# A change to a kernel

A Trainium2 kernel in Tile. Each change is traced through the code before it is run; then its result is given, and at the end why.

## The inputs

From the reference program:

~~~python
D_MODEL = 2048
BATCH = 1
SEQ = 512
DEPTH = 2
HEAD_DIM = 128
H_FOX = 6
H_DSA = 6
H_MEM = 4
D_FOX = H_FOX * HEAD_DIM
D_DSA = H_DSA * HEAD_DIM
D_MEMG = H_MEM * HEAD_DIM
D_MIX = D_FOX + D_DSA + D_MEMG
IDX_HEADS = 16
IDX_DIM = 64
INDEX_TOPK = 256
N_MEM = 256
Q_BLOCK = 128
ROPE_THETA = 10000.0
LN_EPS = 1e-5
ALPHA = (2 * DEPTH) ** 0.25
BETA = (8 * DEPTH) ** -0.25
NEG = -1e30
SPLITS = (
    D_FOX, D_FOX, D_FOX, D_FOX, H_FOX,
    D_DSA, D_DSA, D_DSA, D_DSA,
    IDX_HEADS * IDX_DIM, IDX_DIM, IDX_HEADS,
    D_MEMG, D_MEMG,
)
N_IN = sum(SPLITS)
kernel_name = "hybrid_fox_dsa_memory_deepnorm"
_drawn_inputs = setup_inputs
def setup_inputs(seed: int = 0) -> dict:
    key = jax.random.key(seed)
    ks = jax.random.split(key, 8)
    x = jax.random.normal(ks[0], (BATCH, SEQ, D_MODEL), jnp.float32)
    mem = jax.random.normal(ks[1], (BATCH, N_MEM, D_MODEL), jnp.float32)
    w_in = jax.random.normal(ks[2], (DEPTH, D_MODEL, N_IN), jnp.float32) * D_MODEL ** -0.5
    b_forget = 3.0 + 0.5 * jax.random.normal(ks[3], (DEPTH, H_FOX), jnp.float32)
    w_mem_kv = jax.random.normal(ks[4], (DEPTH, D_MODEL, 2 * D_MEMG), jnp.float32) * D_MODEL ** -0.5
    w_out = jax.random.normal(ks[5], (DEPTH, D_MIX, D_MODEL), jnp.float32) * (D_MIX ** -0.5) * BETA
    ln_gain = 1.0 + 0.05 * jax.random.normal(ks[6], (DEPTH, D_MODEL), jnp.float32)
    ln_bias = 0.02 * jax.random.normal(ks[7], (DEPTH, D_MODEL), jnp.float32)
    return {"x": x, "mem": mem, "w_in": w_in, "b_forget": b_forget, "w_mem_kv": w_mem_kv,
            "w_out": w_out, "ln_gain": ln_gain, "ln_bias": ln_bias}
def setup_inputs(seed=0):
    import zlib
    import numpy as np
    out = dict(_drawn_inputs(seed))
    spreads = {}
    factors = {'mem': 3.724, 'b_forget': 22.944, 'w_mem_kv': 3.653}
    for name, (base, spread) in spreads.items():
        noise = np.random.default_rng([zlib.crc32(name.encode()), seed]).standard_normal(out[name].shape)
        drawn = base * np.exp(spread * noise) if base else spread * noise
        out[name] = __import__('jax').numpy.asarray(drawn.astype(out[name].dtype))
    for name, factor in factors.items():
        out[name] = (out[name] * factor).astype(out[name].dtype)
    return out
~~~

## The kernel

This version passes the check below. Parts that the changes do not touch are left out, as marked.

~~~python
import math
from contextlib import ExitStack
import numpy as np
import concourse.bass as bass
import concourse.tile as tile
from concourse import mybir
from concourse._compat import with_exitstack
from concourse.masks import make_identity
F32 = mybir.dt.float32
F32R = mybir.dt.float32r
AF = mybir.ActivationFunctionType
ALU = mybir.AluOpType
AX = mybir.AxisListType
P = 128
DM = 2048
SEQ = 512
NMEM = 256
DEPTH = 2
KT = DM // P
HD = 128
H_FOX, H_DSA, H_MEM = 6, 6, 4
NH = H_FOX + H_DSA + H_MEM
IDX_HEADS, IDX_DIM = 16, 64
TOPK = 128
THETA = 10000.0
LN_EPS = 1e-5
ALPHA = (2 * DEPTH) ** 0.25
NEG = -1e30
TAKEN = -3e38
SCALE = HD ** -0.5
FQ, FK, FV, FG, FL = 0, 768, 1536, 2304, 3072
DQ, DK, DV, DG = 3078, 3846, 4614, 5382
IQ, IK, IW, MQ, MG = 6150, 7174, 7238, 7254, 7766
PACK = {0: (0, 0, 128), 1: (1, 0, 256), 2: (0, 128, 384), 3: (2, 0, 512)}
BANK_W = (512, 256, 512)
PT_PACK = {0: (0, 0), 1: (1, 0), 3: (1, 384), 2: (2, 0)}
PT_W = (512, 512, 256)
HEADS = (("f", 0), ("f", 4), ("f", 5), ("f", 1), ("d", 0), ("d", 1), ("f", 2), ("d", 2), ("d", 3),
         ("f", 3), ("d", 4), ("d", 5))
EARLY = 4
HEAD_CHUNKS = ([(c, h) for h in range(EARLY, H_FOX) for c in ("fq", "fk")]
               + [(c, h) for h in range(H_DSA) for c in ("dq", "dk")])
def head_number(key):
    return key[1] + {"f": 0, "d": H_FOX, "m": H_FOX + H_DSA}[key[0]]
OUT_GROUPS = ((12, 13, 14, 15), *(tuple(head_number(k) for k in HEADS[i:i + 4]) for i in (0, 4, 8)))
ORDER = [n for g in OUT_GROUPS for n in g]
PRODUCTS = {
    "P1": ("a", "A11", (0, 0), ((0, 0, 1), (0, 1, -1))),
    "P7": ("a", "S3", "T3", ((1, 1, -1),)),
    "Q4": ("a", "A22", "T4", ((1, 0, 1),)),
    "P2": ("b", "A12", (1, 0), ((0, 0, 1),)),
    "Q6": ("c", "S2", "T2", ((1, 0, -1),)),
    "Q5": ("c", "S1", "T1", ((1, 1, 1),)),
    "Q3": ("c", "S4", (1, 1), ((0, 1, 1),)),
}
OUT_ORDER = (("P1", 0), ("P1", 1), ("P7", 0), ("P7", 1), ("Q6", 0), ("Q6", 1), ("Q4", 0), ("Q4", 1),
             ("Q5", 0), ("Q5", 1), ("P2", 0), ("Q3", 0), ("P2", 1), ("Q3", 1))
PAIRS = 4
VALUES, GATES = 2, 5
VAL_FIRST = (("P1", 0), ("P1", 1), ("P7", 0), ("P7", 1), ("P2", 0), ("Q6", 0), ("Q6", 1), ("P2", 1),
             ("Q4", 0), ("Q4", 1))
VAL_SECOND = (("Q5", 0), ("Q5", 1), ("Q3", 0), ("Q3", 1))
VAL_CHAIN = {"P1": "d", "P7": "a", "Q6": "a", "Q4": "a", "P2": "b", "Q5": "c", "Q3": "c"}
VAL_OPENS = ("P1", "P7", "P2", "Q5")
VAL_ENDS = ("P1", "Q4", "P2", "Q3")
GROWN = {"Q6": ("P7", (0, 0)), "Q4": ("Q6", (1, 0))}
def layer_chunks(l):
    out = [("small", l, 0, None)]
    for j in range(8):
        out.append(("iq", l, j, IQ + j * P))
    for j in range(H_MEM):
        out += [("mq", l, j, MQ + j * HD), ("mg", l, j, MG + j * HD)]
    out += [("val", l, j, g) for j in range(2 * PAIRS) for g in range(4)]
    for h in range(EARLY, H_FOX):
        out += [("fq", l, h, FQ + h * HD), ("fk", l, h, FK + h * HD)]
    for h in range(H_DSA):
        out += [("dq", l, h, DQ + h * HD), ("dk", l, h, DK + h * HD)]
    for dc in range(4):
        for g in range(4):
            out.append(("out", l, dc, g))
    return out
def all_chunks():
    out = []
    for l in range(DEPTH):
        out += [("mv", l, 0, g) for g in range(4)]
        out += [("mk", l, j, j * HD) for j in range(H_MEM)]
        out += layer_chunks(l)
    return out
def stream():
    wall = all_chunks()
    where = {c: i for i, c in enumerate(wall)}
    out = []
    def product(kind, l, name, pair, gs=(0, 1)):
        right = PRODUCTS[name][2]
        for g in gs:
            if kind == "val" and name in GROWN:
                of, step = GROWN[name]
                src = ("grown", (of, where[kind, l, 2 * pair + step[1], 2 * step[0] + g]))
            elif isinstance(right, str):
                src = ("sum", (kind, l, right, pair, g))
            else:
                src = ("wall", where[kind, l, 2 * pair + right[1], 2 * right[0] + g])
            out.append(({"val": "vs"}.get(kind, kind), l, (name, pair), g, src))
    for i, c in enumerate(wall):
        kind, l, j = c[:3]
        if kind == "out":
            if c == ("out", l, 0, 0):
                for name, pair in OUT_ORDER:
                    product("out", l, name, pair)
        elif kind == "val":
            if c == ("val", l, 0, 0):
                for order in (VAL_FIRST, VAL_SECOND):
                    for pair in range(PAIRS):
                        for name, g in order:
                            product("val", l, name, pair, (g,))
        else:
            out.append((*c, ("wall", i)))
    return out
def value_columns(j):
    c = [np.arange(b, b + EARLY * HD) for b in (FQ, FK)]
    for starts in ({"f": FV, "d": DV}, {"f": FG, "d": DG}):
        c += [np.arange(HD) + starts[k] + h * HD for k, h in HEADS]
    c = np.concatenate(c)
    return c[j * 512:(j + 1) * 512]
def small_columns():
    c = np.zeros(P, np.int64)
    c[0:64] = np.arange(IK, IK + 64)
    c[64:96] = np.tile(np.arange(IW, IW + 16), 2)
    c[96:128] = np.resize(np.arange(FL, FL + H_FOX), 32)
    return c
@with_exitstack
def kernel_body(
    ctx: ExitStack,
    tc: tile.TileContext,
    wall: bass.AP,
    xt_in: bass.AP,
    x_in: bass.AP,
    memt_in: bass.AP,
    bf_in: bass.AP,
    gain: bass.AP,
    bias: bass.AP,
    gcol_in: bass.AP,
    tabs_in: bass.AP,
    out: bass.AP,
):
    nc = tc.nc
    consts = ctx.enter_context(tc.tile_pool(name="consts", bufs=1))
    raws = ctx.enter_context(tc.tile_pool(name="raws", bufs=3))
    whl = ctx.enter_context(tc.tile_pool(name="whl", bufs=4))
    slots = ctx.enter_context(tc.tile_pool(name="slots", bufs=71))
    tiny = ctx.enter_context(tc.tile_pool(name="tiny", bufs=3))
    psum = ctx.enter_context(tc.tile_pool(name="psum", bufs=8, space=bass.MemoryType.PSUM))
    dram = ctx.enter_context(tc.tile_pool(name="dram", bufs=1, space=bass.MemoryType.DRAM))
    ctx.enter_context(tc.manual_schedule())
    count = [0]
    def uid(name):
        count[0] += 1
        return f"{name}_{count[0]}"
    def slot(name, dt=F32, w=512):
        return slots.tile([P, w], dt, tag="s", name=uid(name))
    def bank(name):
        return psum.tile([P, 512], F32, tag="b", name=uid(name))
    def small(name, w, bufs=3):
        return tiny.tile([P, w], F32, tag=name, name=uid(name), bufs=bufs)
    def split(src, hi, lo):
        nc.scalar.activation(hi, src, AF.Copy)
        nc.vector.tensor_tensor(lo, src, hi.bitcast(F32), op=ALU.subtract)
    def product(ps, a, b, start, stop, more=False):
        (ah, al), (bh, bl) = a, b
        nc.tensor.matmul(ps, ah, bh, start=start, stop=False, skip_group_check=more)
        nc.tensor.matmul(ps, ah, bl, start=False, stop=False, skip_group_check=more)
        nc.tensor.matmul(ps, al, bh, start=False, stop=stop, skip_group_check=more)
    chunks = stream()
    raw, parts = {}, {}
    sums = {}
    grows = {}
    place = {c[:4]: i for i, c in enumerate(chunks)}
    for i, (kind, l, j, g, (how, key)) in enumerate(chunks):
        if how == "grown":
            grows[place[kind, l, (key[0], j[1]), g]] = i
    def load_w(i, pieces=1):
        if i < len(chunks) and chunks[i][4][0] != "grown":
            raw[i] = raws.tile([P, DM], F32, tag="raw", name=uid("raw"))
            w = DM // pieces
            kind, key = chunks[i][4]
            src = wall[key] if kind == "wall" else sums[key]
            for c in range(pieces):
                nc.sync.dma_start(raw[i][:, c * w:(c + 1) * w], src[:, c * w:(c + 1) * w])
                if i < 3 and c * 2 % pieces == 0:
                    load_mem(2 * i + c * 2 // pieces)
    def grow_w(i):
        if i in grows:
            n = grows[i]
            nc.gpsimd.dma_start(raw[n], wall[chunks[n][4][1][1]], accum_op=ALU.add,
                                max_dma_last_dim=4 * DM)
    def last_half(i):
        return i >= len(chunks) - 4
    def split_w(n, pieces=1, between=None):
        i, h = divmod(n, 2)
        if i < len(chunks):
            if last_half(i) and n < 2 * len(chunks) - 3:
                parts[n] = []
                for c in range(2):
                    hi, lo = slot("wh", F32R), slot("wl", F32R)
                    split(raw[i][:, h * 1024 + c * 512:h * 1024 + (c + 1) * 512], hi, lo)
                    parts[n].append((hi, lo))
                return
            hi = whl.tile([P, DM // 2], F32R, tag="whi", name=uid("whi"))
            lo = whl.tile([P, DM // 2], F32R, tag="wlo", name=uid("wlo"))
            w = DM // 2 // pieces
            for c in range(pieces):
                r = slice(c * w, (c + 1) * w)
                split(raw[i][:, h * 1024 + c * w:h * 1024 + (c + 1) * w], hi[:, r], lo[:, r])
                if between and c == 0:
                    between()
            parts[n] = (hi, lo)
            if last_half(i):
                parts[n] = [(hi[:, c:c + 512], lo[:, c:c + 512]) for c in (0, 512)]
            if h:
                t = raw.pop(i)
                if i in grows:
                    raw[grows[i]] = t
    mem_raw = {}
    def load_mem(j):
        mem_raw[j] = slot("memraw")
        nc.sync.dma_start(mem_raw[j], memt_in[:, j * 512:(j + 1) * 512])
    memT = {}
    def split_mem(j):
        hi, lo = slot("memh", F32R), slot("meml", F32R)
        split(mem_raw.pop(j), hi, lo)
        memT[j] = (hi, lo)
    xT = {}
    x_raw = {}
    def load_xt(k):
        x_raw[k] = slot("xraw")
        nc.sync.dma_start(x_raw[k], xt_in[:, k * 512:(k + 1) * 512])
    def split_x(k):
        hi, lo = slot("xh", F32R), slot("xl", F32R)
        split(x_raw.pop(k), hi, lo)
        xT[k] = (hi, lo)
    load_w(0, 4)
    load_w(1, 2)
    load_w(2, 2)
    load_mem(6)
    load_mem(7)
    ident = consts.tile([P, P], F32, name="ident")
    make_identity(nc, ident)
    warm = psum.tile([P, 512], F32, tag="b", name="warm")
    for n in range(18):
        nc.tensor.transpose(warm[:, (n % 4) * P:(n % 4 + 1) * P], ident, ident)
    mhalf = consts.tile([P, 1], F32, name="mhalf")
    nc.gpsimd.memset(mhalf, -0.5)
    tabs = consts.tile([P, 2, SEQ], F32, name="tabs")
    cos_d, sin_d = (tabs[:, i, :] for i in range(2))
    gcol = consts.tile([P, 2, KT], F32, name="gcol")
    bfc = consts.tile([P, DEPTH], F32, name="bfc")
    def load_tables():
        nc.sync.dma_start(bfc[96:96 + H_FOX, :], bf_in)
        nc.sync.dma_start(gcol.rearrange("p a b -> p (a b)"), gcol_in)
        nc.sync.dma_start(tabs.rearrange("p a b -> p (a b)"), tabs_in[:, :2 * SEQ])
    index_tabs = []
    def load_index_tables():
        for c in (2, 3):
            index_tabs.append(slot("tab"))
            nc.sync.dma_start(index_tabs[-1], tabs_in[:, c * SEQ:(c + 1) * SEQ])
# ... lines 266 to 269 left out
    def pool_waits():
        mark, seen = small("mark", 1), small("seen", 1)
        nc.vector.tensor_copy(mark, mhalf)
        nc.gpsimd.tensor_tensor(seen, mark, mhalf, op=ALU.mult)
    SUM_STEPS = {"T1": ((0, 0), (0, 1)), "T3": ((0, 1), (1, 1)), "T2": ("T1", (1, 1)),
                 "T4": ("T2", (1, 0))}
    def block(kind, l, pair, g, step):
        return wall[where[kind, l, 2 * pair + step[1], 2 * step[0] + g]]
    def add_weights(key, src):
        nc.gpsimd.dma_start(sums[key], src, accum_op=ALU.add, max_dma_last_dim=4 * DM)
    def weight_sums(kind, l, names, pairs):
        for name in names:
            for n, step in enumerate(SUM_STEPS[name]):
                for pair in pairs:
                    for g in range(2):
                        key = (kind, l, name, pair, g)
                        if isinstance(step, str):
                            src = sums[kind, l, step, pair, g]
                        else:
                            src = block(kind, l, pair, g, step)
                        if now[1] != "values":
# ... lines 291 to 293 left out
                        else:
                            sums[key] = dram.tile([P, DM], F32, name=uid("sum"))
                            nc.gpsimd.dma_start(sums[key], src)
                        yield
    def paced(gen, steps=2):
        n = 0
        for _ in gen:
            n += 1
            while now[1] == "kv":
                yield 1
            yield {"mem": 1, "heads": 1, "out": 3, "index": 1 + now[0]}.get(now[1], steps)
    def all_sums():
        for l in range(DEPTH):
            yield from paced(weight_sums("val", l, ("T3", "T1"), range(PAIRS)))
            while now != (l, "heads"):
                yield 1
            yield from paced(weight_sums("out", l, ("T3", "T1", "T2", "T4"), range(2)))
    crow_d = [dram.tile([H_FOX, SEQ], F32, name=f"crow{l}") for l in range(DEPTH)]
    v_d = {j: dram.tile([SEQ, 512], F32, name=f"v{j}") for j in range(2 * PAIRS)}
    x1_d = dram.tile([SEQ, DM], F32, name="x1")
    active = []
    now = (0, "index")
    before = []
    def begin(gen, wait=0, last=False, whole=False, but=None):
        active.append([wait, gen, last, whole, but])
    def tick(kind=None, half=False):
        for a in sorted(active, key=lambda a: a[2]):
            if half and a[3] or kind and a[4] == kind:
                continue
            if a[0] > 0:
                a[0] -= 1
                continue
            try:
                a[0] = (next(a[1]) or 1) - 1
            except StopIteration:
                active.remove(a)
    def run_all():
        while active:
            tick()
# ... lines 333 to 335 left out
    def gate(key, ps):
        t = slot("tanh")
        nc.scalar.activation(t, ps, AF.Tanh, scale=0.5)
        nc.vector.scalar_tensor_tensor(t, t, 1.0, ps, op0=ALU.add, op1=ALU.mult)
        gates[key] = t
    def heads_out(n, key, po):
        at = ORDER.index(n)
        kh, i, e = at // 8, at % 8 // 2, at % 2
        g = gates.pop(key)
        for t in range(2):
            if e == 0:
                ys[kh, t, i] = slot("y")
            c = slice(t * 256, (t + 1) * 256)
            nc.vector.scalar_tensor_tensor(ys[kh, t, i][:, e * 256:(e + 1) * 256], po[:, c], 0.5,
                                           g[:, c], op0=ALU.mult, op1=ALU.mult)
# ... lines 351 to 391 left out
    def rope(ps, cos, sin, pairs, rows, name):
        t1, t2 = slot(name), slot(name)
        nc.vector.tensor_tensor(t1[:rows], ps[:rows], cos[:rows], op=ALU.mult)
        for a, b, n in pairs:
            nc.vector.tensor_tensor(t2[a:a + n], ps[b:b + n], sin[b:b + n], op=ALU.mult)
        nc.vector.tensor_tensor(t1[:rows], t1[:rows], t2[:rows], op=ALU.add)
        return t1
    def index_rope(ps, rows, first, eng):
        t1, t2 = slot("rope"), slot("rope")
        cos_i, sin_i = index_tabs
        c = slice(first, SEQ)
        for a, b, n in QUARTERS[:rows // 32]:
            nc.scalar.activation(t2[a:a + n, c], ps[b:b + n, c], AF.Copy)
        nc.vector.tensor_tensor(t1[:rows, c], ps[:rows, c], cos_i[:rows, c], op=ALU.mult)
        nc.vector.tensor_tensor(t2[:rows, c], t2[:rows, c], sin_i[:rows, c], op=ALU.mult)
        eng.tensor_tensor(t1[:rows, c], t1[:rows, c], t2[:rows, c], op=ALU.subtract)
        return t1
    HALVES = ((0, 64, 64), (64, 0, 64))
    QUARTERS = ((0, 32, 32), (32, 0, 32), (64, 96, 32), (96, 64, 32))
    idx = {}
    forget = {}
    def small_work(l, sm):
# ... lines 414 to 427 left out
        yield 1
        nc.vector.tensor_scalar(d, e, 2.0, None, op0=ALU.add)
        nc.vector.reciprocal(d, d)
        nc.vector.tensor_tensor(s, e, d, op=ALU.mult)
        nc.vector.tensor_tensor(s2, s, s, op=ALU.mult)
        nc.vector.tensor_scalar(q, s2, 1.0 / 17, None, op0=ALU.mult)
        for n in (15, 13, 11, 9, 7, 5, 3):
            nc.vector.scalar_tensor_tensor(q, q, 1.0 / n, s2, op0=ALU.add, op1=ALU.mult)
            if n == 11:
                yield 1
        nc.vector.scalar_tensor_tensor(q, q, 1.0, s, op0=ALU.add, op1=ALU.mult)
        nc.vector.tensor_scalar(x, x, 0.0, None, op0=ALU.min)
        nc.vector.scalar_tensor_tensor(q, q, -2.0, x, op0=ALU.mult, op1=ALU.add)
        yield 2
        tp = bank("lft")
        for qb in range(4):
            nc.tensor.transpose(tp[:H_FOX, qb * P:(qb + 1) * P],
                                q[:, qb * H_FOX:(qb + 1) * H_FOX], ident)
        r = slice(0, H_FOX)
        ones, crow = slot("ones"), slot("crow")
        nc.gpsimd.memset(ones[r], 1.0)
        nc.vector.tensor_tensor_scan(crow[r], ones[r], tp[r], 0.0, op0=ALU.mult, op1=ALU.add)
        nc.gpsimd.dma_start(crow_d[l], crow[r])
        yield 3
        tp = bank("cqt")
        for qb in range(4):
            nc.tensor.transpose(tp[:, qb * H_FOX:(qb + 1) * H_FOX],
                                crow[r, qb * P:(qb + 1) * P], ident[r, r])
        cq = small("cq", w, bufs=2)
        nc.scalar.activation(cq, tp[:, :w], AF.Copy, scale=1 / SCALE)
        forget["cq"] = cq
    cks, biases = {}, {}
    def load_ck(l, h):
        cks[h] = slot("ck")
        nc.sync.dma_start(cks[h], bass.AP(tensor=crow_d[l].tensor, offset=crow_d[l].offset + h * SEQ,
                                          ap=[[0, P], [1, SEQ]]))
    def forget_bias(l, h):
        ck = cks.pop(h)
        bt = biases[h] = [slot("bt", w=w) for w in BANK_W]
        for qb in range(4):
            b, off, w = PACK[qb]
            c = qb * H_FOX + h
            nc.gpsimd.tensor_scalar(bt[b][:, off:off + w], ck[:, :w], -1 / SCALE,
                                    forget["cq"][:, c:c + 1], op0=ALU.mult, op1=ALU.add)
            d = bt[b][:, off + w - P:off + w]
            nc.gpsimd.affine_select(out=d, in_=d, compare_op=ALU.is_ge, fill=NEG, base=0,
                                    pattern=[[-1, P]], channel_multiplier=1)
        yield 1
    def index_scores(l):
# ... lines 477 to 479 left out
        for h in range(IDX_HEADS):
            st = idx.pop(("q", h))
            ps = [bank("ix") for _ in range(3)]
            for qb in (1, 2, 3):
# ... lines 484 to 487 left out
            for qb in (1, 2, 3):
# ... lines 489 to 493 left out
                if h == 0:
                    nc.vector.tensor_scalar(a, rel, wq, None, op0=ALU.mult)
                else:
                    nc.vector.scalar_tensor_tensor(a, rel, wq, a, op0=ALU.mult, op1=ALU.add)
            yield 1
        a0 = acc[0][:, 0:P]
        nc.gpsimd.memset(a0, 0.0)
        nc.gpsimd.affine_select(out=a0, in_=a0, compare_op=ALU.is_ge, fill=NEG, base=0,
                                pattern=[[-1, P]], channel_multiplier=1)
        for qb in (1, 2, 3):
            b, off, w = PACK[qb]
            d = acc[b][:, off + w - P:off + w]
            nc.gpsimd.affine_select(out=d, in_=d, compare_op=ALU.is_ge, fill=NEG, base=0,
                                    pattern=[[-1, P]], channel_multiplier=1)
        masks[l] = acc
    def top_keys(l):
        acc = masks[l]
        for qb in (1, 2, 3):
# ... lines 512 to 520 left out
            nc.vector.tensor_scalar(a, a, TAKEN / 2, NEG, op0=ALU.is_gt, op1=ALU.mult)
        chosen.add(l)
    def attend(l, kind, h):
        key = (kind, h)
        if kind == "f":
            bt = pr = biases.pop(h)
        q, k = qs.pop(key), ks.pop(key)
        ps = [bank("s") for _ in range(3)]
        for qb in (3, 1, 0, 2):
# ... lines 530 to 532 left out
        if kind == "d":
            assert l in chosen
            bt = masks[l]
            pr = [slot("pr", w=w) for w in BANK_W]
        nm, sums, rec = small("nm", 4), small("sums", 4), small("rec", 4)
        for qb in (3, 1, 0, 2):
            b, off, w = PACK[qb]
            c = slice(off, off + w)
            nc.vector.tensor_tensor_reduce(pr[b][:, c], ps[b][:, c], bt[b][:, c], -SCALE, -TAKEN,
                                           ALU.add, ALU.min, nm[:, qb:qb + 1])
        for qb in (3, 1, 0, 2):
            b, off, w = PACK[qb]
            nc.scalar.activation(pr[b][:, off:off + w], pr[b][:, off:off + w], AF.Exp,
                                 bias=nm[:, qb:qb + 1], scale=-1.0, accum_out=sums[:, qb:qb + 1])
        def probabilities():
            nc.vector.reciprocal(rec, sums)
            for qb in (3, 1, 0, 2):
                b, off, w = PACK[qb]
                nc.scalar.activation(pr[b][:, off:off + w], pr[b][:, off:off + w], AF.Copy,
                                     scale=rec[:, qb:qb + 1])
        before.append(probabilities)
        n = HEADS.index(key)
        load_head(("g", key), GATES + n // 4, n % 4)
        load_head(("v", key), VALUES + n // 4, n % 4)
        yield 2
        tp = [bank("pt") for _ in range(3)]
        for kt in range(4):
            tb, toff = PT_PACK[kt]
            for qb in range(kt, 4):
                b, off, w = PACK[qb]
                nc.tensor.transpose(tp[tb][:, toff + (qb - kt) * P:toff + (qb - kt + 1) * P],
                                    pr[b][:, off + kt * P:off + (kt + 1) * P], ident)
        pt = []
        for b in range(3):
            w = PT_W[b]
            if w == 512:
                hi, lo = slot("pth", F32R), slot("ptl", F32R)
            else:
                both = slot("pthl", F32R)
                hi, lo = both[:, :w], both[:, w:]
            split(tp[b][:, :w], hi, lo)
            pt.append((hi, lo))
        yield 1
        gate(key, turned(("g", key), "gt"))
        v = slot("vh", F32R), slot("vl", F32R)
        split(vraw.pop(("v", key)), *v)
        yield 1
        po = bank("po")
# ... lines 581 to 586 left out
    def operand(name, i, y):
        left[name, i] = slot("yh", F32R), slot("yl", F32R)
        split(y, *left[name, i])
    def early_operands():
        for i in range(4):
            operand("A11", i, ys[0, 0, i])
            if i % 2:
                yield 1
        yield 1
        for i in range(4):
            operand("S3", i, ys[0, 1, i])
            yield 2
    def first_difference(i):
        a, b = ys[0, 0, i], ys[0, 1, i]
        nc.vector.tensor_tensor(b, a, b, op=ALU.subtract)
    def late_operands():
        for i in range(4):
            t = ys.pop((0, 1, i))
            nc.vector.tensor_tensor(t, t, ys[1, 1, i], op=ALU.add)
            ys["S2", i] = t
            yield 1
            operand("S2", i, t)
            yield 1
        for i in range(4):
            operand("A22", i, ys.pop((1, 1, i)))
            yield 1
        for i in range(4):
            t = ys.pop((0, 0, i))
            nc.vector.tensor_tensor(t, t, ys["S2", i], op=ALU.subtract)
            operand("S1", i, t)
            yield 1
        for i in range(4):
            operand("A12", i, ys[1, 0, i])
            t = ys.pop((1, 0, i))
            nc.vector.tensor_tensor(t, t, ys.pop(("S2", i)), op=ALU.subtract)
            yield 1
            operand("S4", i, t)
            yield 1
    vx, vleft, vraw = {}, {}, {}
    def x_block(t, kh, i, e, part):
        return xT[8 * kh + 2 * i + e][part].bitcast(F32)[:, t * 256:(t + 1) * 256]
    def val_sum(name, i, terms, into=None):
        sums = {t: vx.get((t, i), into) for t, _, _ in terms if isinstance(t, str)}
        dst = vx[name, i] = into or slot("vx")
        for e in range(2):
            d = dst[:, e * 256:(e + 1) * 256]
            halves = [sums[t][:, e * 256:(e + 1) * 256] if isinstance(t, str)
                      else x_block(*t, i, e, h) for t, h, _ in terms]
            acc, signs = halves[0], [op for _, _, op in terms]
            for x, op in zip(halves[1:], signs[1:]):
                nc.vector.tensor_tensor(d, acc, x, op=op)
                acc = d
    def val_hi(name, i):
        hi, lo = vleft[name, i] = slot("vxh", F32R), slot("vxl", F32R)
        nc.scalar.activation(hi, vx[name, i], AF.Copy)
    def val_lo(name, i):
        hi, lo = vleft[name, i]
        nc.vector.tensor_tensor(lo, vx.pop((name, i)), hi.bitcast(F32), op=ALU.subtract)
    def val_operands():
        add, sub = ALU.add, ALU.subtract
        a11, a12, a21, a22 = (0, 0), (0, 1), (1, 0), (1, 1)
        for i in range(4):
            val_sum("S3", i, ((a11, 0, add), (a21, 0, sub), (a11, 1, add), (a21, 1, sub)))
            yield 1
        for i in range(4):
            val_hi("S3", i)
            val_sum("S2", i, (("S3", 0, add), (a22, 0, add), (a22, 1, add)))
            yield 1
            val_lo("S3", i)
            yield 1
        for i in range(4):
            hi, lo = vleft["S2", i] = slot("vxh", F32R), slot("vxl", F32R)
            nc.scalar.activation(hi, vx["S2", i], AF.Copy, scale=-1.0)
            yield 1
            nc.vector.scalar_tensor_tensor(lo, vx["S2", i], -1.0, hi.bitcast(F32),
                                           op0=ALU.mult, op1=ALU.subtract)
        yield from wait_for("P7")
        making.append("S1")
        for n in range(9):
            if n < 4:
                val_sum("S1", n, ((a11, 0, add), ("S2", 0, sub), (a11, 1, add)))
            elif n < 8:
                val_sum("S4", n - 4, ((a12, 0, add), ("S2", 0, sub), (a12, 1, add)),
                        vx.pop(("S2", n - 4)))
            yield 1
            if n == 4:
                yield from wait_for("Q6")
            if n:
                name, i = (("S1", n - 1), ("S4", n - 5))[n > 4]
                val_lo(name, i)
            if n < 8:
                val_hi(*(("S1", n), ("S4", n - 4))[n > 3])
# ... lines 679 to 681 left out
    def wait_for(name):
        while name not in val_done:
            yield 1
    def val_left(name, i, e, st):
        if name in ("A11", "A12", "A22"):
            t, kh = int(name[1]) - 1, int(name[2]) - 1
            c = t * 256 + st * P
            return tuple(a[:, c:c + P] for a in xT[8 * kh + 2 * i + e])
        c = e * 256 + st * P
        return tuple(a[:, c:c + P] for a in vleft[name, i])
    def val_out(name, pair, ps):
        if pair == PAIRS - 1:
            val_done.append(name)
            for k in [k for k in vleft if k[0] == PRODUCTS[name][1]]:
                del vleft[k]
        j = 2 * pair
        for st in range(2):
            m1, m7 = ("M1", pair, st), ("M7", pair, st)
            if name in ("P1", "P7"):
                d = vraw[m1 if name == "P1" else m7] = slot("vraw")
                nc.scalar.activation(d, ps[st], AF.Copy)
            elif name == "P2":
                d = slot("vraw")
                nc.vector.tensor_tensor(d, ps[st], vraw[m1], op=ALU.add)
                begin(store_v(d, (j, st)), 1)
            elif name == "Q6":
                d, e = slot("vraw"), vraw.pop(m7)
                nc.vector.scalar_tensor_tensor(d, ps[st], -1.0, vraw[m1], op0=ALU.mult,
                                               op1=ALU.subtract)
                nc.vector.tensor_tensor(e, e, d, op=ALU.add)
                begin(store_v(d, (j + 1, 2 + st)), 1)
                begin(store_v(e, (j + 1, st)), 1)
            elif name == "Q4":
                d = vraw.pop(m1)
                nc.vector.tensor_tensor(d, d, ps[st], op=ALU.add)
                begin(store_v(d, (j, 2 + st)), 1)
            else:
                d = slot("vraw")
                nc.scalar.activation(d, ps[st], AF.Copy)
                begin(store_v(d, (j + 1, st + 2 * (name == "Q5")), True), 1)
    stored = {}
    def store_v(t, key, add=False):
        stored[key] = stored.get(key, 0) + 1
        j, st = key
        to = v_d[j][st * P:(st + 1) * P, :]
        if add:
            nc.gpsimd.dma_start(to, t, accum_op=ALU.add)
        else:
            nc.gpsimd.dma_start(to, t)
        yield 1
    def load_head(key, j, c):
        assert all(stored[j, st] == 1 + j % 2 for st in range(4))
        t = vraw[key] = slot("vraw")
        nc.sync.dma_start(t.rearrange("p (s c) -> p s c", s=4),
                          v_d[j].rearrange("(s p) c -> p s c", s=4)[:, :, c * HD:(c + 1) * HD])
    def turned(key, name):
        t = vraw.pop(key)
        tp = bank(name)
        for st in range(4):
            nc.tensor.transpose(tp[:, st * P:(st + 1) * P], t[:, st * P:(st + 1) * P], ident)
        return tp
    def load_qk(h):
        for j in range(2):
            load_head(("qk"[j], h), j, h)
    def qk_head(h):
        for name, to in (("q", qs), ("k", ks)):
            tp = turned((name, h), "qk")
            hi, lo = slot("qh", F32R), slot("ql", F32R)
            split(tp, hi, lo)
            to["f", h] = (hi, lo)
            yield 1
    z, stats = {}, {}
    def load_res(l, st, dc):
        z[st, dc] = slot("z")
        src = x_in if l == 0 else x1_d
        nc.gpsimd.dma_start(z[st, dc], src[st * P:(st + 1) * P, dc * 512:(dc + 1) * 512])
    def norm_stats(st):
        mv, rs = small("mv", 2, bufs=4), small("rs", 1, bufs=4)
        nc.vector.bn_aggr(mv, stats.pop(st).rearrange("p (a b) -> p a b", a=8))
        nc.vector.tensor_scalar(rs, mv[:, 1:2], LN_EPS, None, op0=ALU.add)
        nc.gpsimd.tensor_tensor(rs, rs, mhalf, op=ALU.pow)
        return mv, rs
    rows = {}
    def load_row(l, c, eng):
        for name, src in (("g", gain), ("b", bias)):
            t = rows[name, c] = slot("row")
            eng.dma_start(t, bass.AP(tensor=src.tensor, offset=src.offset + l * DM + c * 512,
                                     ap=[[0, P], [1, 512]]))
    def load_rows(l):
        for c in range(4):
            load_row(l, c, nc.gpsimd)
    def normalise(st, c, mv, rs):
        nc.vector.tensor_scalar(z[st, c], z[st, c], mv[:, 0:1], rs, op0=ALU.subtract, op1=ALU.mult)
    def next_x():
        ms = [norm_stats(st) for st in range(4)]
        for c in range(4):
            for st in range(4):
                normalise(st, c, *ms[st])
            yield 1
        for k in range(KT):
            c, o = divmod(k, 4)
            tp = bank("xt")
            for st in range(4):
                nc.tensor.transpose(tp[:, st * P:(st + 1) * P], z[st, c][:, o * P:(o + 1) * P], ident)
            xf, hi, lo = slot("xf"), slot("xh", F32R), slot("xl", F32R)
            nc.scalar.activation(xf, tp, AF.Identity, bias=gcol[:, 1, k:k + 1],
                                 scale=gcol[:, 0, k:k + 1])
            nc.scalar.activation(hi, xf, AF.Copy)
            eng = nc.gpsimd if k % 2 else nc.vector
            eng.tensor_tensor(lo, xf, hi.bitcast(F32), op=ALU.subtract)
            xT[k] = (hi, lo)
            if k % 2:
                yield 1
        for c in range(4):
            for st in range(4):
                nc.gpsimd.dma_start(x1_d[st * P:(st + 1) * P, c * 512:(c + 1) * 512], z.pop((st, c)))
                if st % 2:
                    yield 1
    def residual_rows(l):
        tiles = [(st, c) for c in range(4) for st in range(4)]
        t = {}
        for n in range(len(tiles) + 1):
            if n:
                st, c = tiles[n - 1]
                d = t.pop(n - 1)
                nc.vector.tensor_tensor(d, d, rows["g", c], op=ALU.mult)
                nc.vector.tensor_tensor(d, d, rows["b", c], op=ALU.add)
                nc.gpsimd.dma_start(x1_d[st * P:(st + 1) * P, c * 512:(c + 1) * 512], d)
                if st == 3:
                    del rows["g", c], rows["b", c]
            if n < len(tiles):
                st, c = tiles[n]
                if st == 0:
                    load_row(l - 1, c, nc.sync)
                t[n] = slot("z")
                nc.sync.dma_start(t[n], x1_d[st * P:(st + 1) * P, c * 512:(c + 1) * 512])
            yield 2
    terms = {}
    def residual(st, dc, ps, sign=1, c=slice(0, 512), last=False):
        t = z[st, dc][:, c]
        op = ALU.add if sign > 0 else ALU.subtract
        if (st, dc) not in terms:
            terms[st, dc] = True
            nc.vector.scalar_tensor_tensor(t, t, ALPHA, ps, op0=ALU.mult, op1=op)
        else:
            nc.vector.tensor_tensor(t, t, ps, op=op)
        if last:
            if st not in stats:
                stats[st] = small("stats", 8 * 6, bufs=4)
            for e in range(c.start // 256, c.stop // 256):
                o = 6 * (2 * dc + e)
                nc.vector.bn_stats(stats[st][:, o:o + 6], z[st, dc][:, e * 256:(e + 1) * 256])
    def bias_rows(st):
        nc.gpsimd.dma_start(out[st * P:(st + 1) * P, :],
                            bass.AP(tensor=bias.tensor, offset=bias.offset + (DEPTH - 1) * DM,
                                    ap=[[0, P], [1, DM]]))
    def finish(st):
        mv, rs = norm_stats(st)
        nmr = small("nmr", 1)
        nc.vector.tensor_scalar(nmr, mv[:, 0:1], rs, -1.0, op0=ALU.mult, op1=ALU.mult)
        for c in range(4):
            yield 1
            t = z.pop((st, c))
            nc.scalar.activation(t, t, AF.Identity, bias=nmr, scale=rs)
            nc.vector.tensor_tensor(t, t, rows["g", c], op=ALU.mult)
            nc.gpsimd.dma_start(out[st * P:(st + 1) * P, c * 512:(c + 1) * 512], t,
                                accum_op=ALU.add)
    def finish_at_once(st):
        mv, rs = norm_stats(st)
        t = [z.pop((st, c)) for c in range(4)]
        for n in range(6):
            if n < 4:
                nc.vector.scalar_tensor_tensor(t[n], t[n], mv[:, 0:1], rows["g", n],
                                               op0=ALU.subtract, op1=ALU.mult)
            if n > 1:
                c = n - 2
                nc.vector.scalar_tensor_tensor(t[c], t[c], rs, rows["b", c], op0=ALU.mult,
                                               op1=ALU.add)
                nc.sync.dma_start(out[st * P:(st + 1) * P, c * 512:(c + 1) * 512], t[c])
    out_ps, chains, kept = {}, {}, []
    RES_LOADS = {0: [(st, dc) for dc in (0, 1) for st in (0, 1)],
                 1: [(st, dc) for dc in (2, 3) for st in (0, 1)], 2: [(2, 1), (3, 1)],
                 3: [(2, 3), (3, 3)], 4: [(2, 0), (3, 0)], 5: [(2, 2), (3, 2)]}
    def rows_product(ps, st, some, start, stop, more=False, c=slice(0, 512)):
        for k, (y, e, w) in enumerate(some):
            r = slice(e * 256 + st * P, e * 256 + (st + 1) * P)
            product(ps[:, c], tuple(a[:, r] for a in y), tuple(a[:, c] for a in w),
                    start and k == 0, stop and k == len(some) - 1, more)
    def weight_cols(n, kk):
        return tuple(a[:, kk * P:(kk + 1) * P] for a in parts[n])
    first = {l: min(i for i, c in enumerate(chunks) if c[1] == l) for l in range(DEPTH)}
    for i, (kind, l, j, col, _) in enumerate(chunks):
        late = last_half(i)
        if kind == "out":
            step = OUT_ORDER.index(j)
            name, pair = j
            chain, aname, _, targets = PRODUCTS[name]
            opens = name in ("P1", "P2", "Q6")
            if col == 0:
                if opens:
# ... lines 882 to 892 left out
                if opens:
                    chains[VAL_CHAIN[name], pair] = [bank("v"), bank("v")]
            zs = chains[VAL_CHAIN[name], pair]
        elif kind == "mv":
            if col == 0:
                out_ps = {m: bank("v") for m in range(2)}
        else:
            ps = bank("c")
        for h in range(2):
            n = 2 * i + h
            if h == 0 and i > 0:
                grow_w(i)
                load_w(i + 2)
                if 2 <= i < 6:
                    for k in range(4 * i - 8, 4 * i - 4):
                        load_xt(k)
                elif i == 7:
                    load_tables()
            if n < 6:
                split_mem(n + 2)
            split_w(n + 3)
            for k in range(2 * n - 20, 2 * n - 18) if n < 16 else range(12, 16) if n == 16 else ():
                if k >= 0:
                    split_x(k)
            if kind == "out" and late:
                for e, w in enumerate(parts[n]):
                    kept.append((left[aname, 2 * col + h], e, w))
                    rows_product(zs[0], 0, kept[-1:], len(kept) == 1, h == col == e == 1, not opens)
                if h == col == 1:
                    residual(0, (2, 3)[name == "Q3"], zs[0], last=True)
                if len(kept) == 16:
                    finish_at_once(0)
                    rows_product(chains["b", 1][1], 1, kept[:8], True, True)
                    residual(1, 2, chains["b", 1][1], last=True)
                    for c in (0, 256):
                        ps = bank("z")
                        c = slice(c, c + 256)
                        rows_product(ps, 1, kept[8:], True, True, c=c)
                        residual(1, 3, ps[:, c], 1, c, True)
                    finish_at_once(1)
            elif kind == "out":
                for st in range(2):
                    for e in range(2):
                        r = slice(e * 256 + st * P, e * 256 + (st + 1) * P)
                        product(zs[st], tuple(a[:, r] for a in left[aname, 2 * col + h]),
                                tuple(a[:, e * 512:(e + 1) * 512] for a in parts[n]),
                                opens and col == h == e == 0,
                                col == h == e == 1, not opens)
            elif kind == "vs":
                for st in range(2):
                    for e in range(2):
                        product(zs[st], val_left(aname, 2 * col + h, e, st),
                                tuple(a[:, e * 512:(e + 1) * 512] for a in parts[n]),
                                opens and col == h == e == 0, col == h == e == 1, not opens)
            elif kind == "mv":
                for m in range(2):
# ... lines 949 to 954 left out
            elif kind == "mk":
                for kk in range(8):
# ... lines 957 to 959 left out
                    product(ps[:, :256], weight_cols(n, kk), tuple(a[:, c:c + 256] for a in m),
                            k == 0, k == KT - 1)
            else:
                cols = slice(P if kind == "iq" else 0, SEQ)
                for kk in range(8):
                    k = 8 * h + kk
                    product(ps[:, cols], weight_cols(n, kk), tuple(a[:, cols] for a in xT[k]),
                            k == 0, k == KT - 1)
            del parts[n]
            if h == 0:
                while before:
                    before.pop(0)()
                tick(kind, kind in ("out", "vs"))
        while before:
            before.pop(0)()
        if kind == "mk":
            t = slot("kmem", F32R)
            split(ps[:, :256], t[:, 0:256], t[:, 256:512])
            kmem[l, j] = t
            if j == 3:
                load_index_tables()
        elif kind == "mv" and col == 3:
            vmem[l] = []
            for m in range(2):
# ... lines 984 to 986 left out
        elif kind in ("mq", "fq", "fk"):
            hi, lo = slot("qh", F32R), slot("ql", F32R)
            split(ps, hi, lo)
            (ks if kind == "fk" else qs)[kind[0], j] = (hi, lo)
        elif kind in ("dq", "dk"):
            t = rope(ps, cos_d, sin_d, HALVES, P, "rope")
            hi, lo = slot("qh", F32R), slot("ql", F32R)
            split(t, hi, lo)
            (ks if kind == "dk" else qs)["d", j] = (hi, lo)
        elif kind == "mg":
            gate(("m", j), ps)
        elif kind == "vs":
            if col == 1:
                val_out(name, pair, zs)
                if name in VAL_ENDS:
                    del chains[VAL_CHAIN[name], pair], zs
        elif kind == "small":
            sm = slot("sm")
            nc.scalar.activation(sm, ps, AF.Copy)
            r = slice(96, 96 + H_FOX)
            nc.scalar.activation(sm[r], ps[r], AF.Identity, bias=bfc[r, l:l + 1])
            t = index_rope(ps, 64, 0, nc.vector)
# ... lines 1009 to 1017 left out
        elif kind == "iq":
            t = index_rope(ps, P, P, nc.gpsimd)
            for e in range(2):
                s = slot("iqs", F32R)
                r, o = (slice(0, 64), slice(64, 128)) if e == 0 else (slice(64, 128), slice(0, 64))
                c = slice(P, SEQ)
                nc.scalar.activation(s[r, c], t[r, c], AF.Copy)
                nc.vector.tensor_tensor(s[o, c], t[r, c], s.bitcast(F32)[r, c], op=ALU.subtract)
# ... lines 1026 to 1032 left out
        if kind in ("fk", "dk"):
            begin(attend(l, kind[0], j), 1 + ((kind, j) in (("dk", 0), ("dk", 2), ("dk", 4))), whole=True)
        if kind == "mv" and l > 0:
            now = (l, "kv")
        if kind == "small":
# ... lines 1038 to 1112 left out
    def one(half):
        inv = (THETA ** (-np.arange(half, dtype=np.float64) / half)).astype(np.float32)
        ang = (np.arange(SEQ, dtype=np.float32)[None, :] * inv[:, None]).astype(np.float32)
        ang = ang.astype(np.float64)
        return np.cos(ang).astype(np.float32), np.sin(ang).astype(np.float32)
# ... lines 1118 to 1124 left out
def kernel(x, mem, w_in, b_forget, w_mem_kv, w_out, ln_gain, ln_bias):
# ... lines 1126 to 1132 left out
    for i, (kind, l, j, col) in enumerate(chunks):
# ... lines 1134 to 1162 left out
    args = [nc.dram_tensor(f"in_{n}_dram", a.shape, mybir.dt.from_np(a.dtype), kind="ExternalInput").ap()
            for n, a in arrays.items()]
    args.append(nc.dram_tensor("out_0_dram", (SEQ, DM), F32, kind="ExternalOutput").ap())
# ... lines 1166 to 1170 left out
~~~

## The check

Each version is built for the chip and then run in the instruction-level simulator with its race detector on. The run must end, and the outputs must be finite and agree with the reference within bounds. A version can fail by a data race, a semaphore race, a deadlock, NaN or inf, wrong values, a read of memory that it has not written, or a refusal by the build. The simulator fills memory that was never written with NaN and refuses most reads of bytes that still belong to an earlier tile. Tile gives a tile its slot at its first write; tiles of one tag take their slots in the order in which the code first writes them, while other ready work may be reordered; a deadlock over slots is found when the kernel is built.

## Change 1, to the kernel above

~~~diff
--- before.py
+++ after.py
@@ -64,6 +64,7 @@
 VAL_OPENS = ("P1", "P7", "P2", "Q5")
 VAL_ENDS = ("P1", "Q4", "P2", "Q3")
 GROWN = {"Q6": ("P7", (0, 0)), "Q4": ("Q6", (1, 0))}
+ADD_STEPS = 5
 def layer_chunks(l):
     out = [("small", l, 0, None)]
     for j in range(8):
@@ -145,9 +146,9 @@
 ):
     nc = tc.nc
     consts = ctx.enter_context(tc.tile_pool(name="consts", bufs=1))
-    raws = ctx.enter_context(tc.tile_pool(name="raws", bufs=3))
+    raws = ctx.enter_context(tc.tile_pool(name="raws", bufs=4))
     whl = ctx.enter_context(tc.tile_pool(name="whl", bufs=4))
-    slots = ctx.enter_context(tc.tile_pool(name="slots", bufs=71))
+    slots = ctx.enter_context(tc.tile_pool(name="slots", bufs=67))
     tiny = ctx.enter_context(tc.tile_pool(name="tiny", bufs=3))
     psum = ctx.enter_context(tc.tile_pool(name="psum", bufs=8, space=bass.MemoryType.PSUM))
     dram = ctx.enter_context(tc.tile_pool(name="dram", bufs=1, space=bass.MemoryType.DRAM))
@@ -173,11 +174,14 @@
     chunks = stream()
     raw, parts = {}, {}
     sums = {}
-    grows = {}
+    grows, lends, kept_raw = {}, {}, {}
     place = {c[:4]: i for i, c in enumerate(chunks)}
     for i, (kind, l, j, g, (how, key)) in enumerate(chunks):
         if how == "grown":
             grows[place[kind, l, (key[0], j[1]), g]] = i
+            if j[0] == "Q4":
+                lends[place[kind, l, ("P2", j[1]), g]] = i
+    lent = {i: n for n, i in lends.items()}
     def load_w(i, pieces=1):
         if i < len(chunks) and chunks[i][4][0] != "grown":
             raw[i] = raws.tile([P, DM], F32, tag="raw", name=uid("raw"))
@@ -189,10 +193,17 @@
                 if i < 3 and c * 2 % pieces == 0:
                     load_mem(2 * i + c * 2 // pieces)
     def grow_w(i):
-        if i in grows:
+        if i in grows and grows[i] not in lent:
             n = grows[i]
             nc.gpsimd.dma_start(raw[n], wall[chunks[n][4][1][1]], accum_op=ALU.add,
                                 max_dma_last_dim=4 * DM)
+    def add_w(n):
+        i, h = divmod(n + ADD_STEPS, 2)
+        if i in lent:
+            r = slice(h * 1024, (h + 1) * 1024)
+            nc.vector.tensor_tensor(raw[i][:, r], raw[i][:, r], kept_raw[lent[i]][:, r], op=ALU.add)
+            if h:
+                del kept_raw[lent[i]]
     def last_half(i):
         return i >= len(chunks) - 4
     def split_w(n, pieces=1, between=None):
@@ -220,6 +231,8 @@
                 t = raw.pop(i)
                 if i in grows:
                     raw[grows[i]] = t
+                if i in lends:
+                    kept_raw[i] = t
     mem_raw = {}
     def load_mem(j):
         mem_raw[j] = slot("memraw")
@@ -654,6 +667,7 @@
             yield 1
             val_lo("S3", i)
             yield 1
+        yield 3
         for i in range(4):
             hi, lo = vleft["S2", i] = slot("vxh", F32R), slot("vxl", F32R)
             nc.scalar.activation(hi, vx["S2", i], AF.Copy, scale=-1.0)
@@ -911,6 +925,7 @@
             if n < 6:
                 split_mem(n + 2)
             split_w(n + 3)
+            add_w(n)
             for k in range(2 * n - 20, 2 * n - 18) if n < 16 else range(12, 16) if n == 16 else ():
                 if k >= 0:
                     split_x(k)
~~~

### Trace

1. The hunks, in order.
 - `ADD_STEPS = 5` is a new constant.
 - `raws` goes from 3 to 4 buffers of [128, 2048] fp32, and `slots` from 71 to 67 of [128, 512] 4-byte elements.
 - New dicts `lends` and `lent` map P2 stream indices to Q4 indices and back, and `kept_raw` is a new dict too.
 - `grow_w` skips targets that are in `lent`.
 - The new `add_w(n)` adds half a raw tile on the Vector engine.
 - `split_w` stores a lent raw tile in `kept_raw`.
 - `val_operands` gains a `yield 3`.
 - The main loop calls `add_w(n)` after `split_w(n + 3)`.
 No PSUM bank and no hand-written semaphore changes.

2. Space. One more raw buffer costs 2048 * 4 = 8192 bytes per partition. Four fewer slots return 4 * 512 * 4 = 8192 bytes. The pools' sum is unchanged, so space cannot be the refusal.

3. The index maps. In one pair with base b, `VAL_FIRST` places P1 at b, b+1; P7 at b+2, b+3; P2 g0 at b+4; Q6 at b+5, b+6; P2 g1 at b+7; Q4 at b+8, b+9. The stream renames "val" to "vs", and `place` is keyed by the stream's own entries, so `place[kind, l, ("P2", j[1]), g]` resolves with kind "vs". Hence `grows` holds b+2→b+5, b+3→b+6, b+5→b+8, b+6→b+9, `lends` holds b+4→b+8, b+7→b+9, and `lent` is its inverse. `lends` values are unique, so the inversion loses nothing.

4. Is the lent block the one that the removed DMA added? The DMA read `wall[chunks[n][4][1][1]]`, which for Q4 is step (1, 0): `where[kind, l, 2 * pair + 0, 2 * 1 + g]`. P2 has `right` = (1, 0), and its wall source is `where[kind, l, 2 * pair + right[1], 2 * right[0] + g]`, the same block with the same g. P2 is not in `GROWN` and its raw tile is never a target of `grow_w`, so the bytes remain the unmodified block. `split` only reads its source. Both forms add with ALU.add in fp32, so values agree.

5. Does the remaining growth still happen? For Q6, `grows[b+2] = b+5` and b+5 is not in `lent`, so the accumulating DMA at i = b+2 goes on, into the tile put there at n = 2b+2 (i = b+1). At i = b+5 the old DMA into b+8 is skipped, which is the addition that `add_w` replaces.

6. Order of writes and reads for Q4 g0. Chunk c is split at n = 2c-3 and 2c-2. The handover `raw[b+8] = t` happens at n = 2b+8. `kept_raw[b+4]` is set at n = 2b+6. `add_w` reaches b+8 half 0 when n+5 = 2b+16, n = 2b+11, and half 1 at n = 2b+12, where `del kept_raw[lent[i]]` follows. The splits of b+8 come at n = 2b+13 and 2b+14. Each half is therefore added once, after Q6's splits read the old value and before Q4's split. The column slices, 0:1024 and 1024:2048, match `split_w`'s.

7. Q4 g1, the tighter one. `raw[b+9]` is set at n = 2b+10. `kept_raw[b+7]` is set at n = 2(b+7)-2 = 2b+12. The first addition is at n = 2b+13, the second at 2b+14; splits of b+9 come at 2b+15 and 2b+16. Would a KeyError arise? The name is set one half earlier, so no; with `ADD_STEPS` 6 it would have rested on the call coming after `split_w` in the same half. Near the stream's end `i in lent` is false, so no stray index occurs.

8. The new instruction itself. `nc.vector.tensor_tensor` has two SBUF fp32 inputs and an SBUF fp32 output, all starting at partition 0 over 128 partitions. The Trainium skill's warning about two SBUF inputs in different quadrants does not apply. The output equals in0 exactly, with step 1, and tensor_tensor has no 2-port mode, so the split-halves overlap hazard does not arise. Its Vector neighbour before is the `subtract` of `split`; Tile tracks RAW and WAR on the tiles, including the ScalarE reads of the tile in Q6's split and the Q6 DMA write, so nothing is left unordered.

9. Raw buffers: can the fourth slot run short? Loads: b at i = b-2, up to b+4 at i = b+2, then b+7 at i = b+5, then b+10 at i = b+8.
 - At i = b+5, live: P7 g0's tile (last read n = 2b+14), P7 g1's tile (n = 2b+16) and P2 g0's tile (last read n = 2b+12). With the new one that is 4 of 4. P1's tiles ended at n = 2b-2 and 2b.
 - At i = b+8, P7 g0's and both P2 tiles are finished; only P7 g1's tile is live.
 - At i = b+9 that tile has ended too.
 With the old 3 buffers this would have jammed; with 4 the count fits, even if slots were taken strictly in rotation: six loads per pair, and the tile four loads earlier is always already dead. The other phases keep at most what 3 buffers held.

10. Is a lent tile kept too long? `kept_raw` is deleted after half 1, and `raw.pop` drops Q4's own reference at its last split. No tile is read after its slot could pass on.

11. The `slots` tag at 67. Would some point of program order hold more than 67 live tiles? In the values phase `xT` holds 32, S3 parts 8, S2 sums 4, S2 parts 8, plus P1/P7 outputs, masks and memory operands. The `yield 3` postpones eight S2 part tiles by two extra ticks beyond an ordinary yield and more relative to no gap, so it acts exactly on one such peak. The starting points of the generators (lines 1038 to 1112), parts of `index_scores`, `top_keys` and `attend` are left out, so the total cannot be formed; no printed line shows 68.

12. Is S2 still ready for Q6? S2's parts start after S3's last `val_lo`, and are needed from i = b+5, with i = 0, 1 in column 0 and i = 2, 3 in column 1. The S3 parts are needed at b+2, and the first pair has P7's two chunks and P2 between. `lo` of i is written after one `yield 1`, so S2 completes four ticks after the pause. Whether it is in time depends on the start of `val_operands`, which is left out. `wait_for("P7")` follows and is met only when pair 3's P7 is out, thirty chunks on, so S1 and S4 are not delayed by the pause. `vx["S2", i]` persists until S4 pops it, after this loop, so no read of a missing sum arises.

13. Weighing. The reuse is sound: the same block, added once, ahead of the split, and four raw buffers exactly suffice. The riskiest new access is the read of `kept_raw[b+7]` at n = 2b+13, closed by `kept_raw[i] = t` at n = 2b+12. What stays open is the slot count at 67: if too low, it would be a deadlock at the build. The added pause works towards that lower count. The forecast is that it passes, with a slot deadlock as the main alternative.

Verdict before the run: it passes the check (chance of passing: 74 in 100).

### Result

The version deadlocked.

~~~text
DeadlockException: Deadlock detected!
Tile xl_1930_9267 (needed by I-9270, InstTensorTensor from kernel.py::805) is waiting for a slot of tag 's' of pool 'slots' (bufs=67); all of that tag's slots are held by kmem_1914_9204, memh_1761_8511, memh_1768_8549, memh_1780_8601, memh_1787_8639, memh_1796_8685, memh_1806_8729, memh_1813_8773, memh_1820_8811, meml_1762_8512, meml_1769_8550, meml_1781_8602, meml_1788_8640, meml_1797_8686, meml_1807_8730, meml_1814_8774, meml_1821_8812, vh_1888_9093, vh_1890_9097, vl_1889_9094, vl_1891_9098, xf_1928_9265, xh_1848_8943, xh_1852_8954, xh_1859_8983, xh_1863_8994, xh_1869_9021, xh_1873_9032, xh_ [cut]
If the tiles on a line above must be live at the same time, raise bufs= for their tag or give some of them another tag.
  line 1181, in kernel: with tile.TileContext(nc) as tc:
~~~

## Trying a fix

The slot tag is full in `next_x`: the Vector `tensor_tensor` for `xl_1930` finds all 67 slots held. The message is cut, but apart from `xh` tiles it shows 22 holders: one `kmem`, eight `memh`, eight `meml`, four `vh`/`vl`, one `xf`. The code accounts for the other 45 if k = 14: 15 `xh`, 14 `xl` and 16 `z`. The sixteen `z` tiles live on because their stores to `x1_d` follow the whole `KT` loop. This `xl` is the 68th, and k = 15 reaches 71, the old `bufs`; `bufs=67` set the fault off. A repair has to free four slots here. Each `z` column group is last transposed at `o == 3`, so storing it then does this; raising `bufs` would spend the space given to `raws`.

~~~diff
--- before.py
+++ after.py
@@ -805,11 +805,10 @@
             eng.tensor_tensor(lo, xf, hi.bitcast(F32), op=ALU.subtract)
             xT[k] = (hi, lo)
+            if o == 3:
+                for st in range(4):
+                    nc.gpsimd.dma_start(x1_d[st * P:(st + 1) * P, c * 512:(c + 1) * 512],
+                                        z.pop((st, c)))
             if k % 2:
                 yield 1
-        for c in range(4):
-            for st in range(4):
-                nc.gpsimd.dma_start(x1_d[st * P:(st + 1) * P, c * 512:(c + 1) * 512], z.pop((st, c)))
-                if st % 2:
-                    yield 1
     def residual_rows(l):
         tiles = [(st, c) for c in range(4) for st in range(4)]
~~~

By k = 15 three column groups, twelve `z` tiles, are stored and released, so the same count is about 59 of 67. The stores read normalised tiles that nothing writes again, and they come earlier than before, so later reads of `x1_d` stay behind them. The generator ends eight ticks sooner, which could move left-out work. The main risk is a second peak above 67 in layer 1, with `residual_rows` or the last heads, that this deadlock hid. Chance of passing: 70 in 100.

The patched version passed the check.

The pass bears out the cause and clears the feared second peak for this check; the patched version was not run on a chip. One number was wrong. "k = 15 reaches 71": by the cause's own sum, 22 + 16 + 16 + 16 gives 70, so three freed slots suffice, not "four". The patch cures the fault, keeps the whole change, and gives up only the spacing of the stores at two per tick.

## Why change 1 failed

The deciding rule is Tile's, as the message prints it: a tile waits while all slots of its tag are held. Here the releases of the `z` tiles hang on stores that stand after the whole `KT` loop, later in program order than the waiting tile, and the build did not bring them forward. Before the change, `bufs=71` covered `next_x` with the late stores. The patched version sends the same `z` data to `x1_d`, only sooner.

On a chip. The build stops while the instructions are being ordered, so no program exists and nothing reaches a chip.

The trace in hindsight. Step 11 went wrong. It tested only the values phase and closed with "the total cannot be formed; no printed line shows 68". No step visited `next_x`, which is printed in full and where `z` meets the new `xT` parts. The 16 `memT` parts that layer 1's "mk" chunks still read, and the four tiles that `vmem` likely takes as hi/lo pairs for two `m`, could have been added from the code. The line that starts `next_x` is left out, but it has to build layer 1's `xT` after layer 0's last "out" chunk and before layer 1's "small" chunk, which is where the "mv" and "mk" chunks stand.

Step 11 also concluded that `yield 3` "acts exactly on one such peak". Nothing printed ties the pause to a peak, and the deadlock lies in another phase. Step 13 then took the pause as working "towards that lower count", an assumption from the edit's look. The deciding steps on space, order and the raw buffers, 2, 4, 6, 7 and 9, hold.

To carry over. When a change lowers `bufs` of a shared tag, count the live tiles at every phase that uses the tag, above all where one set is held while its replacement is built, here `z` against `xT` in `next_x`, and look for releases placed after the whole loop.
